# A change to a kernel

A Trainium2 kernel in raw Bass. Each change is traced through the code before it is run; then its result is given, and at the end why.

## The inputs

From the reference program:

~~~python
D_MODEL = 1024
BATCH = 1
SEQ = 1024
DEPTH = 2
DEC_BATCH = 8
DEC_SEQ = 1
PAST_LEN = 256
PAGE_SIZE = 128
N_A_LAYERS = DEPTH // 2
N_B_LAYERS = DEPTH - N_A_LAYERS
GROUP_SIZE = 16
N_GROUPS = D_MODEL // GROUP_SIZE
STATE_DIM = 64
N_HEADS = 8
HEAD_DIM = D_MODEL // N_HEADS // 2
ROT_DIM = HEAD_DIM // 4
ROPE_THETA = 500000.0
D_FF = ((8 * D_MODEL // 3 + 255) // 256) * 256
Q_BLOCK = 128
EPS = 1e-5
NEG = -1e30
kernel_name = "yoco_s5_diffattn_step"
~~~

The reference program's inputs, by name, type and shape:

~~~text
x_prompt: float32 [1, 1024, 1024]
x_sample: float32 [8, 1, 1024]
cache_k: float32 [20, 128, 8, 2, 64]
cache_v: float32 [20, 128, 8, 128]
state_ssm_re: float32 [1, 8, 64, 64]
state_ssm_im: float32 [1, 8, 64, 64]
page_table: int32 [8, 2]
mix_norm: float32 [2, 1024]
ffn_norm: float32 [2, 1024]
kv_norm: float32 [1024]
final_norm: float32 [1024]
ssm_a_re: float32 [1, 64, 64]
ssm_a_im: float32 [1, 64, 64]
ssm_log_dt: float32 [1, 64]
ssm_b_re: float32 [1, 64, 64, 16]
ssm_b_im: float32 [1, 64, 64, 16]
ssm_c_re: float32 [1, 64, 16, 64]
ssm_c_im: float32 [1, 64, 16, 64]
ssm_d: float32 [1, 1024]
glu_w_a: float32 [1, 1024, 1024]
glu_w_b: float32 [1, 1024, 1024]
w_q: float32 [1, 1024, 1024]
w_k: float32 [1024, 1024]
w_v: float32 [1024, 1024]
lambda_q1: float32 [1, 64]
lambda_k1: float32 [1, 64]
lambda_q2: float32 [1, 64]
lambda_k2: float32 [1, 64]
subln: float32 [1, 128]
w_o: float32 [1, 1024, 1024]
ffn_w_gate: float32 [2, 1024, 2816]
ffn_w_up: float32 [2, 1024, 2816]
ffn_w_down: float32 [2, 2816, 1024]
~~~

## The kernel

This version passes the check below. Parts that the changes do not touch are left out, as marked.

~~~python
import math
from contextlib import ExitStack
import numpy as np
import concourse.bass as bass
from concourse import mybir
F32 = mybir.dt.float32
F32R = mybir.dt.float32r
BF16 = mybir.dt.bfloat16
I32 = mybir.dt.int32
ALU = mybir.AluOpType
ACT = mybir.ActivationFunctionType
AXX = mybir.AxisListType.X
ds = bass.ds
P = 128
DM = 1024
KT = DM // P
SEQ = 1024
NS = 8
T = SEQ + NS
NC = 3
CW = T // NC
TB = CW // 4
# ... lines 23 to 32 left out
NG = 64
ST = 64
L = 8
NB = SEQ // L
PAIRS = NG // 2
PARTS = 4
PP = PAIRS // PARTS
GP = NG // PARTS
KQ = KT // PARTS
NW = 9
NJ, NI = 16, 8
NN = NW + NJ + NI
BW = NS + NB
HW_ = NS + 1 + NB
UW = 2 * NS + NB
# ... lines 48 to 65 left out
def build(nc, d):
    ctx = ExitStack()
    with ctx:
        top = [((nc.sbuf_base + 31) // 32) * 32]
        def place(name, shape, dt, at=None):
            size = int(np.prod(shape[1:])) * (2 if dt == BF16 else 4)
            size = (size + 31) // 32 * 32
            if at is None:
                at = top[0]
                top[0] += size
                return nc.alloc_sbuf_tensor_at(name, shape, dt, offset=at)
            off = at[0]
            at[0] += size
            assert at[0] <= at[1], (name, at)
            return nc.alloc_sbuf_tensor_at(name, shape, dt, offset=off)
        def sem(name):
            return ctx.enter_context(nc.semaphore(name))
        X_AT = top[0]
        X = place("X", [P, KT, T], F32)
        RAW_AT = top[0]
# ... lines 86 to 97 left out
        std = place("std", [P, NC, 4], F32)
        rstd = place("rstd", [P, NC, 4], F32)
# ... lines 100 to 117 left out
        act_hi = place("act_hi", [P, KT, T], F32R)
        act_lo = place("act_lo", [P, KT, T], F32R)
        HID_AT = top[0]
        hid_hi = place("hid_hi", [P, 2, 2, T], F32R)
        hid_lo = place("hid_lo", [P, 2, 2, T], F32R)
# ... lines 123 to 125 left out
        sq = place("sq", [P, 3, CW], F32, misc)
        acc = place("acc", [P, NC, CW], F32, misc)
        tmp = place("tmp", [P, 4, CW], F32, misc)
        R = place("R", [P, T], F32, misc)
        gate = place("gate", [P, NC, CW], F32, misc)
        Z = nc.alloc_sbuf_tensor_at("Z", [P, KT, T], F32, offset=HID_AT)
        Y = nc.alloc_sbuf_tensor_at("Y", [P, KT, T], F32, offset=ACT_AT)
        rx = [X_AT, X_AT + KT * T * 4]
        sinT = place("sinT", [P, PAIRS, NN], F32, rx)
        cosT = place("cosT", [P, PAIRS, NW], F32, rx)
        W_p = [place(f"W_{n}", [P, PP, L, 16], F32, rx) for n in ("rr", "ii", "ri", "ir")]
        b_in = place("b_in", [P, 2, PAIRS, 16], F32, rx)
        c_in = place("c_in", [P, 2, PAIRS, 16], F32, rx)
        negid = place("negid", [P, P], F32, rx)
# ... lines 140 to 149 stand in the diff
        d32 = place("d32", [32, 2, PAIRS], F32, ra)
        delta = place("delta", [32, 16], F32, ra)
        gb = place("gb", [P, PAIRS, 16], F32, ra)
        stdb = place("stdb", [P, UW], F32, ra)
        Rb = place("Rb", [P, UW], F32, ra)
        decay = place("decay", [P, PAIRS, NW], F32, ra)
        A_re = place("A_re", [P, PAIRS, NW], F32, ra)
# ... lines 157 to 185 stand in the diff
        re_ = [HID_AT, MISC_AT]
        stage = place("stage", [P, 4, T], F32, re_)
        roped = place("roped", [P, 2, T], F32, re_)
        rtmp = gate[:].rearrange("p n t -> p (n t)")
        cosr = place("cosr", [P, T], F32, re_)
        sinr = place("sinr", [P, T], F32, re_)
        rf = [ACT_AT, HID_AT]
        kh = place("kh", [P, 2, SEQ], F32, rf)
        qz = place("qz", [P, 2, 2, SEQ], F32, rf)
        vT = nc.alloc_sbuf_tensor_at("vT", [P, 2, SEQ], F32, offset=RAW_AT)
        vtok = place("vtok", [P, 2, KT, P], F32, rf)
        prob = place("prob", [P, 2, 2, SEQ], F32, rf)
        wmix = place("wmix", [P, 2, SEQ], F32, rf)
        wT = place("wT", [P, 2, SEQ], F32, rf)
        junk = place("junk", [P, P], F32, rf)
        O = nc.alloc_sbuf_tensor_at("O", [P, NH, KT, P], F32, offset=HID_AT)
# ... lines 202 to 209 left out
        oS = nc.alloc_sbuf_tensor_at("oS", [P, NS, NH], F32, offset=HID_AT + NH * KT * P * 4)
        assert HID_AT + (NH * KT * P + NS * NH) * 4 <= MISC_AT
# ... lines 212 to 214 left out
        wpad = nc.alloc_sbuf_tensor_at("wpad", [P, NPG, NS, NH, NS], F32, offset=RAW_AT + 8192)
        vpg = nc.alloc_sbuf_tensor_at("vpg", [P, 4, DM], F32, offset=MISC_AT)
        pair = [ctx.enter_context(nc.psum_tensor(f"pair{i}", [P, 1024], F32)) for i in range(4)]
        bank = [pair[i // 2][:, (i % 2) * 512:(i % 2) * 512 + 512] for i in range(8)]
        const0_in, const_in, b_loaded = sem("const0_in"), sem("const_in"), sem("b_loaded")
        x_in = [sem(f"x_in{n}") for n in range(NC)]
        w_in = [sem(f"w_in{r}") for r in range(4)]
        w_split, w_used = sem("w_split"), sem("w_used")
        w_hi_done = sem("w_hi_done")
# ... lines 224 to 228 left out
        xb_in = [sem(f"xb_in{j}") for j in range(XCH)]
        nb_sq, nb_ss, nb_std = sem("nb_sq"), sem("nb_ss"), sem("nb_std")
        s5_act = sem("s5_act")
        s5_pad = sem("s5_pad")
        s5_small = sem("s5_small")
        s5_zero = sem("s5_zero")
        s5_w, s5_g = sem("s5_w"), sem("s5_g")
        s5_sum, s5_sin, s5_sq, s5_cb, s5_sb = (sem(x) for x in ("s5_sum", "s5_sin", "s5_sq", "s5_cb", "s5_sb"))
        s5_bb, s5_bp = sem("s5_bb"), sem("s5_bp")
        s5_t, s5_rt, s5_k, s5_kc = (sem(x) for x in ("s5_t", "s5_rt", "s5_k", "s5_kc"))
        s5_v, s5_vs, s5_vsc, s5_h, s5_fin = (sem(x) for x in ("s5_v", "s5_vs", "s5_vsc", "s5_h", "s5_fin"))
        s5_y, s5_gelu = sem("s5_y"), sem("s5_gelu")
        s5_ti = sem("s5_ti")
        z_in = [sem(f"z_in{i}") for i in range(3)]
        t_in, z_out, ssm_out = (sem(x) for x in ("t_in", "z_out", "ssm_out"))
        z_hi, z_lo = sem("z_hi"), sem("z_lo")
        gl_ready, gl_sig, gl_mul, gl_done = (sem(x) for x in ("gl_ready", "gl_sig", "gl_mul", "gl_done"))
        gu_ready, gu_silu, hid_tmp, hid_hi_s, hid_lo_s = (
            sem(x) for x in ("gu_ready", "gu_silu", "hid_tmp", "hid_hi_s", "hid_lo_s"))
        dn_ready, dn_added = sem("dn_ready"), sem("dn_added")
        kv_ready, kv_evicted, kv_roped = sem("kv_ready"), sem("kv_evicted"), sem("kv_roped")
        kv_out = [sem(f"kv_out{i}") for i in range(4)]
        rope_in, rope_out = sem("rope_in"), sem("rope_out")
        lam_done = sem("lam_done")
        hd_in = [sem(f"hd_in{i}") for i in range(2)]
        a_vt, a_v, a_s, a_max, a_exp, a_mix = (sem(x) for x in ("a_vt", "a_v", "a_s", "a_max", "a_exp", "a_mix"))
        a_r, a_tr, a_wt, a_o, a_oa, a_oc = (sem(x) for x in ("a_r", "a_tr", "a_wt", "a_o", "a_oa", "a_oc"))
# ... lines 256 to 275 left out
        def cs(n):
            return slice(n * CW, (n + 1) * CW)
# ... lines 278 to 301 left out
        def _(sp):
# ... lines 303 to 309 left out
            for j in range(XCH):
                g0 = (j % 2) * (GP // 2)
                sp.dma_start(ublk[j // 2][:, g0:g0 + GP // 2, :], d["x_b"][:, j * (GP // 2):(j + 1) * (GP // 2), :]
                             ).then_inc(xb_in[j], 16)
                if j == 0:
# ... lines 315 to 319 left out
                    const(h0[:], d["s_h0"])
            const(ones[:], d["c_ones"])
            const(gains[:], d["gains"])
            const(identb[:], d["c_identb"])
            const(maskb[:], d["c_maskb"])
            for j in range(4):
                const(lamv[:, j, :], d["lam"][j:j + 1, :].to_broadcast([P, HD]))
            const(gsub[:], d["subln"])
            const(sel[:], d["c_sel"])
            const(pairsel[:], d["c_pairsel"])
            const(evenodd[:], d["c_evenodd"])
# ... lines 331 to 345 stand in the diff
                for n in range(L):
                    for g2 in range(2):
                        sp.dma_start(TM[16 * n:16 * n + 16, :, g2, (L - 1 - n) * 16:P],
                                     Kc[16 * g2:16 * g2 + 16, :, 0:(n + 1) * 16]).then_inc(t_in, 16)
                if q == PARTS - 1:
                    sp.wait_ge(t_in, 256 * PARTS)
                    sp.wait_ge(s5_sb, PARTS)
# ... lines 353 to 372 stand in the diff
                        sp.wait_ge(w_split, b * 4 + (first + r - 3))
                        sp.dma_start(w_raw[:, r, :],
                                     d["w"][ds(b * 4 + (first + r), 1)].rearrange("o p n -> (o p) n")
                                     ).then_inc(w_in[r], 16)
            load_units(4, SEG1)
            for x in range(4):
                sp.wait_ge(kv_out[x], n_out[x])
            sp.wait_ge(rope_out, 64)
            sp.wait_ge(kv_evicted, 6 * 3 * KT // 2)
# ... lines 382 to 384 left out
            def load_head(h, par):
                for c in range(2):
                    rows = slice(64 * c, 64 * c + 64)
                    for dst, src in ((kh[rows, par, :], k_v), (qz[rows, par, c, :], q_v)):
                        sp.dma_start(dst,
                                     src[ds(h, 1), c, :, :, 0:SEQ].rearrange("o m j t -> (o m) j t")
                                     ).then_inc(hd_in[par], 16)
                sp.dma_start(vT[:, par, :], d["vt"][ds(h, 1), :, 0:SEQ].rearrange("o e t -> (o e) t")
# ... lines 393 to 433 left out
            for n in range(NC):
                sp.wait_ge(y_done, 8 * n + 8)
                sp.dma_start(d["y_t"].rearrange("(k p) t -> p k t", p=P)[:, :, cs(n)], Y[:, :, cs(n)]
                             ).then_inc(y_out, 16)
            sp.wait_ge(y_out, 16 * NC)
            sp.wait_ge(ssm_out, 32)
        @block.gpsimd
        def _(pool):
            g = nc.gpsimd
            def split(u, r, q, first):
                pool.wait_ge(w_in[r], q * 16 + 16)
                if not first:
                    pool.wait_ge(w_used, u - 2)
                    settle(pool)
                g.tensor_copy(w_hi[:, r, :], w_raw[:, r, :]).then_inc(w_hi_done, 1)
                pool.wait_ge(w_hi_done, u + 1)
                settle(pool)
                g.tensor_tensor(w_lo[:, r, :], w_raw[:, r, :], w_hi[:, r, :].bitcast(F32), ALU.subtract
                                ).then_inc(w_split, 1)
            def split_units(first, last):
                with pool.Fori(first // 4, last // 4) as b:
                    for r in range(4):
                        split(b * 4 + r, r, b, False)
            g.memset(bpad[:], 0.0).then_inc(s5_pad, 1)
# ... lines 458 to 464 stand in the diff
            split_units(4, SEG1)
            pool.wait_ge(kv_ready, 9 * KT // 2)
            pool.wait_ge(w_split, SEG1)
            g.memset(qz[64:P, :, 0, :], 0.0).then_inc(q_zero, 1)
            pool.wait_ge(q_zero, 1)
            g.memset(qz[0:64, :, 1, :], 0.0).then_inc(q_zero, 1)
            pool.wait_ge(q_zero, 2)
            with pool.Fori(0, NS // 2) as bb:
                for par in range(2):
# ... lines 474 to 486 left out
        def _(act):
            a = nc.scalar
            def square(v, i, k, n):
                if v or i >= 3:
                    act.wait_ge(nm_add, i + (24 * v - 2))
                a.activation(sq[:, n if v == 1 else i % 3, :], X[:, k, cs(n)], ACT.Square).then_inc(nm_sq, 1)
# ... lines 493 to 496 left out
            def row(v, n):
                act.wait_ge(nm_bc, 3 * v + n + 1)
                a.activation(R[:, cs(n)], bank[6][:, 0:CW], ACT.Copy).then_inc(nm_r, 1)
            def high(w, first, last):
                for i in range(first, last):
                    n, k = i // KT, i % KT
                    act.wait_ge(at_tmp, 24 * w + i + 1)
                    a.activation(act_hi[:, k, cs(n)], tmp[:, i % 4, :], ACT.Copy).then_inc(at_hi, 1)
# ... lines 505 to 523 left out
            a.activation(sinT[:, :, 0:NW], sinT[:, :, 0:NW], ACT.Sin, scale=SIN_SCALE)
            a.activation(cosT[:], cosT[:], ACT.Sin, scale=SIN_SCALE).then_inc(s5_act, 1)
            for j in range(XCH):
                g0 = (j % 2) * (GP // 2)
# ... lines 528 to 532 left out
                a.activation(sqb[:, j % 2], ublk[j // 2][:, g0:g0 + GP // 2, :], ACT.Square).then_inc(nb_sq, 1)
            act.wait_ge(nb_ss, XCH)
            a.activation(stdb[:], bank[6][:, 0:UW], ACT.Sqrt, scale=1.0 / DM, bias=eps_t[:]).then_inc(nb_std, 1)
            def tables(q):
                CB, SB = CBs[q % 2], SBs[q % 2]
                flat = [x[:].rearrange("p a i j -> p (a i j)") for x in (CB, SB, CBt)]
                act.wait_ge(s5_sum, q + 1)
# ... lines 540 to 549 left out
            def padded(q):
# ... lines 551 to 555 left out
                for g2 in range(2):
                    rows = slice(64 * g2, 64 * g2 + 64)
                    last = a.activation(bpad[rows, q % 2, :, :, g2, :], bbar[rows, q % 2, 0:2], ACT.Copy)
                last.then_inc(s5_bp, 1)
            def turned(q):
                if q:
                    act.wait_ge(s5_vs, q)
                for r in range(4):
                    act.wait_ge(s5_t, 4 * q + r + 1)
                    a.activation(RT[:, 2 * r:2 * r + 2, :, :].rearrange("p a c n -> p (a c n)"),
                                 bank[4 + r], ACT.Copy).then_inc(s5_rt, 1)
            def samples(q):
                act.wait_ge(s5_vs, q + 1)
                if q >= 2:
                    act.wait_ge(s5_h, 2 * (q - 1))
                a.activation(vsb[:, q % 2].rearrange("p a x b -> p (a x b)"), bank[7][:, 0:2 * PP * NS], ACT.Copy
                             ).then_inc(s5_vsc, 1)
            def kernel_out(q):
                if q:
                    act.wait_ge(t_in, 256 * q)
                for r in range(2):
# ... lines 577 to 586 stand in the diff
                                 ACT.Gelu_apprx_tanh).then_inc(s5_gelu, 1)
            padded(0)
            tables(0)
            turned(0)
# ... lines 591 to 612 stand in the diff
                act.wait_ge(gl_done, m * 3 + (GL0 + n + 1))
                act.wait_ge(nm_add, m * 3 + (24 + n - 2))
                settle(act)
                a.activation(sq[:, n, :], X[:, ds(m, 1), cs(n)].rearrange("p o t -> p (o t)"), ACT.Square
                             ).then_inc(nm_sq, 1)
            with act.Fori(0, KT - 1) as m:
                for n in range(NC):
                    glu(m, n)
            def ffn_gate(f, tile, base):
                t = tile % 2
                par = (tile // 2) % 2
                for n in range(NC):
                    i = base + (3 * tile + n)
                    act.wait_ge(gu_ready, i + 1)
                    a.activation(gate[:, n, :], bank[2 * n][:, 0:CW], ACT.Silu).then_inc(gu_silu, 1)
                    act.wait_ge(hid_tmp, i + 1)
                    a.activation(hid_hi[:, par, t, cs(n)], tmp[:, n, :], ACT.Copy).then_inc(hid_hi_s, 1)
# ... lines 630 to 660 left out
            for tt in range(3 * KT):
                if tt % 2 == 0:
# ... lines 663 to 667 left out
                    for n in range(NC):
                        act.wait_ge(kv_ready, 3 * p + n + 1)
                        for x in range(2):
                            a.activation(stage[:, slots[tt + x][0], cs(n)], bank[2 * n + x][:, 0:CW], ACT.Copy,
# ... lines 672 to 674 left out
                slot, rot = slots[tt]
                which, m = (d["kt"], d["vt"], d["qt"])[tt // KT], tt % KT
                if not rot:
                    act.wait_ge(kv_evicted, 6 * (tt // 2) + 6)
                    act.dma_start(which[m], stage[:, slot, :]).then_inc(kv_out[slot], 16)
                    seen[slot] += 16
# ... lines 681 to 685 left out
            a.activation(qrow[:].rearrange("b c m j -> b m c j"),
                         pair[3][0:NS, :].rearrange("b (m c j) -> b m c j", m=8, c=HC), ACT.Copy
# ... lines 688 to 690 left out
            def v_rows(h, par):
                act.wait_ge(a_vt, h + 1)
                a.activation(vtok[:, par].rearrange("p b e -> p (b e)"), pair[2][:], ACT.Copy).then_inc(a_v, 1)
            def evict(v, c):
# ... lines 695 to 698 left out
                a.activation(wT[:, c % 2, 0:n], pair[2][:, 0:n], ACT.Copy).then_inc(a_wt, 1)
# ... lines 700 to 720 left out
            def rms(first, last):
                act.wait_ge(a_oa, last + 1)
                a.activation(orst[:, first:last], oss[:, first:last], ACT.Sqrt, scale=1.0 / P, bias=eps_t[:]
# ... lines 724 to 735 left out
            def head_high(h):
                act.wait_ge(on_tr, h + 1)
                a.activation(act_hi[:, h, 0:SEQ], pair[h % 2][:], ACT.Copy, scale=gsub[:]).then_inc(on_hi, 1)
            head_high(0)
            act.wait_ge(d_w, 1)
            a.activation(wtok[:].rearrange("p a b -> p (a b)"), bank[5][:, 0:192], ACT.Copy).then_inc(d_wc, 1)
# ... lines 742 to 746 left out
            a.activation(orow, pair[2][0:NS, :], ACT.Copy).then_inc(d_row, 1)
# ... lines 748 to 751 left out
            a.activation(act_hi[:, :, SEQ:T].rearrange("p h b -> p b h"), oS[:], ACT.Copy).then_inc(d_hi, 1)
# ... lines 753 to 756 left out
            for p in range(KT // 2 - 1):
                for n in range(NC):
# ... lines 759 to 763 left out
        def _(dve):
# ... lines 765 to 767 left out
            def add_square(v, i, n, wait=None):
                dve.wait_ge(nm_sq, i + (24 * v + 1))
                if wait is not None:
                    dve.wait_ge(nm_add, wait)
                slot = n if v == 1 else i % 3
                tt(acc[:, n, :], acc[:, n, :], sq[:, slot, :], ALU.add).then_inc(nm_add, 1)
# ... lines 774 to 786 left out
            def scaled(out, k, n, g, sl=None, view=lambda x: x):
                cols = cs(n) if sl is None else sl
                return v_.scalar_tensor_tensor(out, view(X[:, k, cols]), gains[:, g, k:k + 1], view(R[:, cols]),
                                               ALU.mult, ALU.mult)
            def normalise(v, w, g, first, last):
                def low(i):
                    dve.wait_ge(at_hi, 24 * w + i + 1)
                    n, k = i // KT, i % KT
                    tt(act_lo[:, k, cs(n)], tmp[:, i % 4, :], act_hi[:, k, cs(n)].bitcast(F32), ALU.subtract
                       ).then_inc(at_lo, 1)
                for i in range(first, last):
# ... lines 798 to 818 left out
            def norm_after_down(f, v, normal):
# ... lines 820 to 823 left out
                for q in range(24):
                    dve.wait_ge(dn_ready, base + (q + 1))
                    x = X[:, q % 8, cs(q // 8)]
                    tt(x, x, bank[q % 6][:, 0:CW], ALU.add).then_inc(dn_added, 1)
# ... lines 828 to 856 left out
            S9, SN = [P, PAIRS, NW], [P, PAIRS, NN]
            tt(decay[:], bc(lam, 2, S9), bc(nvec[:, 0:NW], 1, S9), ALU.mult).then_inc(s5_small, 1)
# ... lines 859 to 874 left out
            c.step(v_.tensor_scalar(pl[:, :, 0:NW], ph[:, :, 0:NW], 0.25, None, ALU.add))
            c.step(v_.tensor_scalar(cw, pl[:, :, 0:NW], MAGIC, MAGIC, ALU.add, ALU.subtract))
            tt(cw, pl[:, :, 0:NW], cw, ALU.subtract).then_inc(s5_small, 1)
            dve.wait_ge(s5_act, 3)
            c.add(tt(A_re[:], decay[:], cosT[:], ALU.mult))
            c.add(tt(A_im[:], decay[:], sinT[:, :, 0:NW], ALU.mult))
            c.add(v_.scalar_tensor_tensor(A_ni[:], sinT[:, :, 0:NW], -1.0, decay[:], ALU.mult, ALU.mult))
# ... lines 882 to 896 left out
            W4, B3 = [P, PP, L, 16], [P, PP, 16]
            S4, G4 = [P, PP, NI, NJ], [P, PP, NW, 16]
            def angles(q):
                pr = slice(q * PP, q * PP + PP)
                if q >= 2:
                    dve.wait_ge(s5_h, 2 * (q - 1))
                tt(CBs[q % 2][:], bc(sinT[:, pr, NW + NJ:NN], 3, S4), bc(sinT[:, pr, NW:NW + NJ], 2, S4), ALU.add
                   ).then_inc(s5_sum, 1)
# ... lines 905 to 908 left out
            def powers(q):
                pr = slice(q * PP, q * PP + PP)
                G_re, G_im = G_r[q % 2], G_i[q % 2]
                if q >= 2:
                    dve.wait_ge(s5_y, 8 * (q - 1))
                c_r, c_i = (bc(c_in[:, x, pr, :], 2, G4) for x in range(2))
                ar, ai = (bc(x[:, pr, :], 3, G4) for x in (A_re, A_im))
                c.add(tt(G_re[:], c_r, ar, ALU.mult))
                c.step(tt(G_t[:], c_i, ai, ALU.mult))
                tt(G_re[:], G_re[:], G_t[:], ALU.subtract).then_inc(s5_g, 1)
                c.add(tt(G_im[:], c_r, bc(A_ni[:, pr, :], 3, G4), ALU.mult))
                dve.wait_ge(s5_g, 2 * q + 1)
                c.step(tt(G_t[:], c_i, ar, ALU.mult))
                tt(G_im[:], G_im[:], G_t[:], ALU.subtract).then_inc(s5_g, 1)
                dve.wait_ge(s5_g, 2 * q + 2)
            def weights(q):
                pr, bb = slice(q * PP, q * PP + PP), bbar[:, q % 2]
# ... lines 926 to 936 left out
                if q:
                    dve.wait_ge(s5_t, 4 * q)
                ar, ai = bc(A_re[:, pr, 0:L], 3, W4), bc(A_im[:, pr, 0:L], 3, W4)
# ... lines 940 to 943 left out
            def states(q):
                pr, Hq = slice(q * PP, q * PP + PP), H[q % 2]
                CB, SB = CBs[q % 2], SBs[q % 2]
                dve.wait_ge(s5_vsc, q + 1)
                for x in range(2):
                    tt(hs[:, x, pr, :], hs[:, x, pr, :], vsb[:, q % 2, :, x, :], ALU.add)
                if q >= 2:
                    dve.wait_ge(s5_y, 8 * (q - 1))
                for x in range(2):
                    v_.tensor_copy(Hq[:, x, :, 0:NS], h0[:, x, pr, :])
                    v_.memset(Hq[:, x, :, NS:NS + 1], 0.0)
                dve.wait_ge(s5_sb, q + 1)
                for m in range(2):
                    dve.wait_ge(s5_v, 2 * q + m + 1)
                    if q or m:
                        dve.wait_ge(s5_h, 2 * q + m)
                    am = slice(4 * m, 4 * m + 4)
# ... lines 961 to 970 left out
                    for pp in range(4 * m, 4 * m + 4):
                        for x in range(2):
                            row = Vp[:, x, pp, :]
                            c.add(v_.tensor_tensor_scan(row, decay[:, q * PP + pp, NW - 1:NW].to_broadcast([P, NB]),
# ... lines 975 to 977 left out
                    g0, g1 = Vp[:, 0, am, :], Vp[:, 1, am, :]
                    h_r, h_i = (Hq[:, x, am, NS + 1:HW_] for x in range(2))
                    c.add(tt(h_r, g0, cb, ALU.mult))
                    c.add(tt(tw[:, 0], g1, sb_, ALU.mult))
                    c.add(tt(h_i, g0, sb_, ALU.mult))
                    c.step(tt(tw[:, 1], g1, cb, ALU.mult))
                    c.add(tt(h_r, h_r, tw[:, 0], ALU.subtract))
                    tt(h_i, h_i, tw[:, 1], ALU.add).then_inc(s5_h, 1)
                dve.wait_ge(s5_h, 2 * q + 2)
                for x in range(2):
                    last = v_.tensor_copy(fin[:, x, pr, :], Hq[:, x, :, HW_ - 1:HW_])
                if q == PARTS - 1:
                    last.then_inc(s5_fin, 1)
            def inputs(q):
                tt(ublk[q][:], ublk[q][:], bc(Rb[:], 1, [P, GP, UW]), ALU.mult).then_inc(u_done, 1)
            dve.wait_ge(b_loaded, 48)
            c.add(tt(b_in[:], b_in[:], bc(gb[:], 1, [P, 2, PAIRS, 16]), ALU.mult))
# ... lines 995 to 1003 left out
            S8 = [P, PAIRS, NS]
            s8 = Vp[:].rearrange("p x a n -> p (x a n)")[:, 0:PAIRS * NS].rearrange("p (a n) -> p a n", n=NS)
            a1r, a1i = bc(A_re[:, :, 1], 2, S8), bc(A_im[:, :, 1], 2, S8)
            c.add(tt(hs[:, 0], a1r, h0[:, 0], ALU.mult))
            c.add(tt(s8, a1i, h0[:, 1], ALU.mult))
            c.step(tt(d32[:, 0], d32[:, 0], d32[:, 1], ALU.mult))
            c.step(tt(hs[:, 0], hs[:, 0], s8, ALU.subtract))
            c.add(tt(hs[:, 1], a1r, h0[:, 1], ALU.mult))
            c.add(tt(s8, a1i, h0[:, 0], ALU.mult))
            dve.wait_ge(s5_pad, 2)
            c.add(tt(dI[0:32], bc(delta[:], 1, [32, PAIRS, 16]), bc(d32[:, 0], 2, [32, PAIRS, 16]), ALU.mult))
            c.sync()
            tt(hs[:, 1], hs[:, 1], s8, ALU.add).then_inc(s5_small, 1)
# ... lines 1017 to 1019 left out
            for q in range(PARTS):
                states(q)
                if q + 1 < PARTS:
                    powers(q + 1)
                if q + 2 < PARTS:
                    weights(q + 2)
                    angles(q + 2)
                    inputs(q + 2)
                if q + 1 < PARTS:
                    sines(q + 1)
            lv = lamv[:].rearrange("p (a b) n -> p a b n", a=2)
            c.step(tt(lv[:, :, 0, :], lv[:, :, 0, :], lv[:, :, 1, :], ALU.mult))
            c.add(v_.tensor_scalar(gsub[:], gsub[:], 1.0 - LAM_INIT, None, ALU.mult))
# ... lines 1033 to 1038 stand in the diff
                tt(act_lo[:, k, SEQ:T], Z[:, k, SEQ:T], act_hi[:, k, SEQ:T].bitcast(F32), ALU.subtract
                   ).then_inc(z_lo, 1)
            def glu(m, n, last=False):
                dve.wait_ge(gl_sig, m * 3 + (n + 1))
                if last and n == 2:
                    dve.wait_ge(at_lo, KT)
                tt(tmp[:, n, :], bank[2 * n][:, 0:CW], gate[:, n, :], ALU.mult).then_inc(gl_mul, 1)
                dve.wait_ge(gl_mul, m * 3 + (n + 1))
                x = X[:, ds(m, 1), cs(n)].rearrange("p o t -> p (o t)")
                tt(x, x, tmp[:, n, :], ALU.add).then_inc(gl_done, 1)
# ... lines 1049 to 1051 left out
            for n in range(NC):
                dve.wait_ge(x_in[n], 16)
            with dve.Fori(0, KT - 1) as m:
                for n in range(NC):
                    glu(m, n)
            def hidden(tile, base):
                for n in range(NC):
# ... lines 1059 to 1062 left out
                    tt(tmp[:, n, :], gate[:, n, :], bank[2 * n + 1][:, 0:CW], ALU.mult).then_inc(hid_tmp, 1)
                    dve.wait_ge(hid_hi_s, i + 1)
                    h = (slice(None), (tile // 2) % 2, tile % 2, cs(n))
                    tt(hid_lo[h], tmp[:, n, :], hid_hi[h].bitcast(F32), ALU.subtract).then_inc(hid_lo_s, 1)
            def down(base):
                for q in range(24):
                    dve.wait_ge(dn_ready, base + (q + 1))
                    x = X[:, q % 8, cs(q // 8)]
                    tt(x, x, bank[(6 + q) % 8][:, 0:CW], ALU.add).then_inc(dn_added, 1)
            def ffn(f, v, normal):
                hidden(0, 66 * f)
                hidden(1, 66 * f)
                with dve.Fori(0, (NIT - 1) // 2) as b:
                    for half in range(2):
                        hidden(2 + 2 * half, b * 12 + 66 * f)
                        hidden(3 + 2 * half, b * 12 + 66 * f)
                        down(b * 48 + (24 * half + 264 * f))
                norm_after_down(f, v, normal)
            norm_after(1, 0, 2, lambda n: glu(KT - 1, n, True))
            ffn(0, 2, lambda first, last: normalise(2, 1, 4, first, last))
            for kvq_tile in range(3 * KT):
                if kvq_tile == 2 * KT - 2:
                    for n in range(NC):
# ... lines 1086 to 1089 left out
                slot = slots[kvq_tile][0]
                if slots[kvq_tile][1]:
                    if m == 0:
                        continue
                    x1, x2 = stage[:, slots[kvq_tile - 1][0], :], stage[:, slot, :]
# ... lines 1095 to 1102 left out
                    v_.tensor_copy(keep[:, 0:2, :], roped[:, :, SEQ:T]).then_inc(d_smp, 2)
                    v_.memset(dsc[:, 2:3], 0.0).then_inc(kv_roped, 1)
                else:
                    v_.tensor_copy(keep[:, m, :], stage[:, slot, SEQ:T]).then_inc(d_smp, 1)
# ... lines 1107 to 1170 left out
            def head_low(h):
                dve.wait_ge(on_hi, h + 1)
                v_.scalar_tensor_tensor(act_lo[:, h, 0:SEQ], pair[h % 2][:], gsub[:],
                                        act_hi[:, h, 0:SEQ].bitcast(F32), ALU.mult, ALU.subtract).then_inc(on_lo, 1)
# ... lines 1175 to 1198 left out
            tt(act_lo[:, :, SEQ:T].rearrange("p h b -> p b h"), oS[:],
               act_hi[:, :, SEQ:T].bitcast(F32).rearrange("p h b -> p b h"), ALU.subtract).then_inc(d_lo, 1)
            clear_sums(3)
            def out_pair(p, n):
                dve.wait_ge(op_ready, 3 * p + n + 1)
                for x in range(2):
                    o = X[:, 2 * p + x, cs(n)]
                    tt(o, o, bank[2 * n + x][:, 0:CW], ALU.add).then_inc(op_added, 1)
# ... lines 1207 to 1210 left out
            for p in range(KT // 2 - 1):
                for n in range(NC):
                    out_pair(p, n)
            norm_after(3, 3, 3, lambda n: out_pair(KT // 2 - 1, n))
            def final(first, last):
                for i in range(first, last):
                    n, k = i // KT, i % KT
                    dve.wait_ge(nm_r, 3 * 4 + n + 1)
                    scaled(Y[:, k, cs(n)], k, n, 5).then_inc(y_done, 1)
            ffn(1, 4, final)
        @block.tensor
        def _(pe):
# ... lines 1223 to 1231 left out
                              ones[:, 0:1], True, True)
                last.then_inc(nm_ss, 1)
            def spread(v, n):
                pe.wait_ge(nm_diag, 3 * v + n + 1)
                if v or n:
                    pe.wait_ge(nm_r, 3 * v + n)
                for j in range(4):
                    last = mm(bank[6][:, j * TB:(j + 1) * TB], ones[0:TB, :], diag[:, j, :], True, True)
                last.then_inc(nm_bc, 1)
            def norm_beside(v, items):
# ... lines 1242 to 1249 stand in the diff
                    if first and k == 0:
                        ins.then_inc(w_used, 1)
# ... lines 1252 to 1259 stand in the diff
                    beside[n, 0]()
                dense(bank[2 * n + 1][:, 0:CW], (u + 1) % 4, n, act_hi, act_lo).then_inc(ready, 1)
                if (n, 1) in beside:
                    beside[n, 1]()
            pe.wait_ge(const0_in, n_const[0])
            pe.wait_ge(const_in, n_const[1])
            for j in range(XCH):
                pe.wait_ge(nb_sq, j + 1)
                for g in range(GP // 2):
                    last = mm(bank[6][:, 0:UW], blk1[:], sqb[:, j % 2, g, :], j == 0 and g == 0,
                              j == XCH - 1 and g == GP // 2 - 1)
                last.then_inc(nb_ss, 1)
            def inputs(q):
# ... lines 1273 to 1278 left out
                if q >= 2:
                    pe.wait_ge(s5_gelu, 8 * (q - 1))
                for r in range(4):
# ... lines 1282 to 1286 left out
                    last.then_inc(s5_t, 1)
# ... lines 1288 to 1291 left out
                for m in range(2):
                    for pp in range(4):
                        for x in range(2):
                            for g2 in range(2):
                                pi = 4 * m + pp
                                last = mm(bank[2 * m + x][64 * g2:64 * g2 + 64, pp * NB:(pp + 1) * NB],
                                          RT[:, pi, x, 64 * g2:64 * g2 + 64], ublk[q][:, 2 * pi + g2, 2 * NS:UW],
                                          True, True)
                    last.then_inc(s5_v, 1)
                for pi in range(PP):
                    for x in range(2):
                        for g2 in range(2):
                            last = mm(bank[7][64 * g2:64 * g2 + 64, (2 * pi + x) * NS:(2 * pi + x + 1) * NS],
                                      RT[:, pi, x, 64 * g2:64 * g2 + 64], ublk[q][:, 2 * pi + g2, 0:NS], True, True)
                last.then_inc(s5_vs, 1)
            def kernels(q):
                G_re, G_im = G_r[q % 2], G_i[q % 2]
                pe.wait_ge(s5_g, 2 * q + 2)
# ... lines 1310 to 1312 left out
                for r in range(2):
                    if q:
                        pe.wait_ge(s5_gelu, 8 * (q - 1) + r + 5)
                    for x in range(4):
                        pi = 4 * r + x
                        out = bank[4 + r][0:32, x * P:(x + 1) * P]
                        mm(out, bpad[:, q % 2, 0, pi].rearrange("p g h -> p (g h)"),
                           G_re[:, pi, 0:L, :].rearrange("p n h -> p (n h)"), True, False)
                        mm(out[:, 0:16], ident[:, 0:32], dI[:, q * PP + pi, :], False, False)
                        last = mm(out, bpad[:, q % 2, 1, pi].rearrange("p g h -> p (g h)"),
                                  G_im[:, pi, 0:L, :].rearrange("p n h -> p (n h)"), False, True)
                    last.then_inc(s5_k, 1)
            def outputs_s5(q):
                G_re, G_im, Hq = G_r[q % 2], G_i[q % 2], H[q % 2]
                pe.wait_ge(t_in, 256 * q + 256)
                if q + 1 < PARTS:
                    pe.wait_ge(s5_vsc, q + 2)
                for it in range(4):
                    pe.wait_ge(s5_h, 2 * q + it // 2 + 1)
                    if it >= 2:
                        pe.wait_ge(s5_gelu, 8 * q + 2 * it - 2)
                    at = 4 + 2 * (it % 2)
                    for y in range(2):
                        pi = 2 * it + y
                        for Gx, x in ((G_re, 0), (G_im, 1)):
                            for g2 in range(2):
                                rows = slice(64 * g2, 64 * g2 + 64)
                                t_.matmul(bank[at + g2][:, y * BW:(y + 1) * BW],
                                          Gx[rows, pi, 1:NW, :].rearrange("p n h -> p (n h)"), Hq[rows, x, pi, 0:BW],
                                          start=y == 0 and x == 0, stop=False, skip_group_check=True)
                    for g2 in range(2):
                        for y in range(2):
                            pi = 2 * it + y
                            last = t_.matmul(bank[at + g2][:, y * BW:(y + 1) * BW], TM[:, pi, g2, :],
                                             ublk[q][:, 2 * pi + g2, NS:UW], start=False, stop=y == 1,
                                             skip_group_check=True)
                        last.then_inc(s5_y, 1)
            inputs(0)
            kernels(0)
            for q in range(PARTS):
                if q + 1 < PARTS:
                    inputs(q + 1)
# ... lines 1355 to 1366 stand in the diff
            glu(KT // 2 - 1, 0)
            last_chunks, first_chunks = norm_beside(1, (22, 23))
            glu(KT // 2 - 1, 1, last_chunks)
            def ffn(f, w, first_chunks, v):
                u0, hb, db = (U_FFN0, U_FFN1)[f], 66 * f, DN0 + 264 * f
                def gate_up(b, u, tile, spare, beside={}):
                    pe.wait_ge(w_split, b * 12 + (u + 2))
                    for n in range(NC):
                        if tile == 0:
# ... lines 1376 to 1378 left out
                        if spare is not None:
                            pe.wait_ge(dn_added, b * 48 + (db + spare(n)))
                        pair_of_units(n, u, gu_ready, beside)
                def down(b, u, i):
                    pe.wait_ge(w_split, b * 12 + (u + 2))
                    for q in range(24):
# ... lines 1385 to 1391 left out
                        down_tile(bank[(6 + q) % 8][:, 0:CW], u, i, q)
                def down_tile(out, u, i, q):
                    n, j = q // 8, q % 8
                    for t in range(2):
                        wh, wl = (x[:, (u + t) % 4, j * P:(j + 1) * P] for x in (w_hi, w_lo))
                        hh, hl = (x[:, i % 2, t, cs(n)] for x in (hid_hi, hid_lo))
# ... lines 1398 to 1405 left out
                def down_last(u, i):
                    pe.wait_ge(w_split, u + 2)
                    for q in range(24):
# ... lines 1409 to 1411 left out
                        down_tile(bank[q % 6][:, 0:CW], u, i, q)
# ... lines 1413 to 1422 left out
                for b in range((NIT - 1) // 2):
                    for half in range(2):
                        u = u0 + 4 + 6 * half
                        for t in range(2):
                            spare = (lambda n: 24 * half - 4 + 2 * n)
                            gate_up(b, u + 2 * t, 2 + 2 * half + t, spare if t == 0 else None)
                        down(b, u + 4, half)
                down_last(u0 + 4 + 60, NIT - 1)
            ffn(0, 0, first_chunks, 2)
            def projections(b, x, w=0, beside={}):
                pe.wait_ge(w_split, b * 4 + (U_KVQ + x + 2))
                for n in range(NC):
# ... lines 1435 to 1438 left out
                    pair_of_units(n, U_KVQ + x, kv_ready, beside)
# ... lines 1440 to 1553 left out
            for p in range(KT // 2):
                pe.wait_ge(w_split, U_O + 2 * p + 2)
                for n in range(NC):
                    pe.wait_ge(op_added, OP0 + 6 * (p - 1) + 2 * n + 2)
                    pair_of_units(n, U_O + 2 * p, op_ready, last_chunks if p == KT // 2 - 1 else {}, p > 0)
# ... lines 1559 to 1561 left out
def constants():
    f = np.float32
    nvec = np.concatenate([np.arange(NW), L * np.arange(NJ), L * NJ * np.arange(NI)]).astype(f)
    p = np.arange(P)
    inv = (f(500000.0) ** (-np.arange(0, ROT, 2, dtype=f) / f(ROT))).astype(f)
    pos = np.concatenate([np.arange(SEQ), np.full(NS, NPG * PAGE)]).astype(f)
# ... lines 1568 to 1604 left out
def kernel(x_prompt, x_sample, cache_k, cache_v, state_ssm_re, state_ssm_im, page_table,
# ... lines 1606 to 1613 left out
    def by_state(x):
        x = x.reshape((PAIRS, P) + x.shape[2:])
        return np.moveaxis(x, 1, 0)
    def by_pair(x):
        return x.reshape(PAIRS, 32).T
    def by_block(prompt, sample):
        rows = np.zeros((L, 16, NG, UW), np.float32)
        rows[0, :, :, 0:NS] = sample.reshape(NS, NG, 16).transpose(2, 1, 0)
        rows[L - 1, :, :, NS:2 * NS] = rows[0, :, :, 0:NS]
        rows[..., 2 * NS:] = prompt.reshape(NB, L, NG, 16)[:, ::-1].transpose(1, 3, 2, 0)
        return rows.reshape(P, NG, UW)
    are, aim, ldt = np_(ssm_a_re)[0], np_(ssm_a_im)[0], np_(ssm_log_dt)[0]
    arrays = {
        "x_t": np.concatenate([np_(x_prompt)[0].T, np_(x_sample)[:, 0].T], axis=1),
# ... lines 1628 to 1646 left out
    outs = {"kt": (KT, P, T), "vt": (KT, P, T), "y_t": (DM, T), "ssm_p": (P, 2, PAIRS, 1),
            "ssm_s": (P, 2, PAIRS, NS)}
    scratch = {"z": (DM, T), "qt": (KT, P, T), "qrow": (NS, DM)}
# ... lines 1650 to 1661 left out
    k = r["kt"].reshape(KT, NH, 2, 8, T).transpose(4, 1, 2, 0, 3).reshape(T, NH, 2, HD)
    v = r["vt"].transpose(2, 0, 1)
    y = r["y_t"].T
    def states(x, n):
        return x.reshape(P, PAIRS, n).transpose(2, 1, 0).reshape(1, n, NG, ST)
    sp_, ss = r["ssm_p"], r["ssm_s"]
    return (y[None, :SEQ], y[SEQ:, None], k[None, :SEQ], v[None, :SEQ], states(sp_[:, 0], 1), states(sp_[:, 1], 1),
            k[SEQ:, None], v[SEQ:, None], states(ss[:, 0], NS), states(ss[:, 1], NS))
~~~

## The check

Each version is built for the chip and then run in the instruction-level simulator with its race detector on. The run must end, and the outputs must be finite and agree with the reference within bounds. A version can fail by a data race, a semaphore race, a deadlock, NaN or inf, wrong values, a read of memory that it has not written, or a refusal by the build. The simulator fills memory that was never written with NaN and refuses most reads of bytes that still belong to an earlier tile.

## Change 1, to the kernel above

~~~diff
--- before.py
+++ after.py
@@ -140,10 +140,7 @@
         blk1 = place("blk1", [P, P], F32, rx)
         ra = [ACT_AT, HID_AT]
         a_in = place("a_in", [P, 3, PAIRS], F32, ra)
-        h0 = place("h0", [P, 2, PAIRS, NS], F32, ra)
-        hs = place("hs", [P, 2, PAIRS, NS], F32, ra)
         vsb = place("vsb", [P, 2, PP, 2, NS], F32, ra)
-        fin = place("fin", [P, 2, PAIRS, 1], F32, ra)
         one_t = place("one_t", [P, 1], F32, ra)
         nvec = place("nvec", [P, NN], F32, ra)
         sm = place("sm", [P, 16, PAIRS], F32, ra)
@@ -157,29 +154,36 @@
         A_im = place("A_im", [P, PAIRS, NW], F32, ra)
         A_ni = place("A_ni", [P, PAIRS, NW], F32, ra)
         bbar = place("bbar", [P, 2, 3, PP, 16], F32, ra)
-        H = [place(f"H{i}", [P, 2, PP, HW_], F32, ra) for i in range(2)]
-        ublk2 = place("ublk2", [P, GP, UW], F32, ra)
+        rw = [RAW_AT + 16384, RAW_AT + 3 * 16384]
+        H = [place(f"H{i}", [P, 2, PP, HW_], F32, x) for i, x in ((0, ra), (1, rw))]
+        ublk0 = place("ublk0", [P, GP, UW], F32, ra)
+        ublk1 = place("ublk1", [P, GP, UW], F32, ra)
         rb = [HID_AT, END]
         assert PP * 2 * P <= KQ * T
         RT = place("RT", [P, PP, 2, P], F32, rb)
+        rb[0] = HID_AT + KQ * T * 4
         sqb = nc.alloc_sbuf_tensor_at("sqb", [P, 2, GP // 2, UW], F32, offset=rb[0])
         Vp = place("Vp", [P, 2, PP, NB], F32, rb)
         tw = place("tw", [P, 2, 4, NB], F32, rb)
+        ublk2 = place("ublk2", [P, GP, UW], F32, rb)
+        zblk = place("zblk", [P, GP, BW], F32, rb)
         TM = place("TM", [P, PP, 2, P], F32, rb)
-        zblk = place("zblk", [P, GP, BW], F32, rb)
-        ublk3 = place("ublk3", [P, GP, UW], F32, rb)
         dI = place("dI", [P, PAIRS, 16], F32, rb)
         G_t = place("G_t", [P, PP, NW, 16], F32, rb)
-        rw = [RAW_AT + 16384, RAW_AT + 3 * 16384]
-        G_r = [place(f"G_re{i}", [P, PP, NW, 16], F32, x) for i, x in ((0, rw), (1, ra))]
-        G_i = [place(f"G_im{i}", [P, PP, NW, 16], F32, x) for i, x in ((0, rw), (1, ra))]
-        ublk = [place(f"ublk{i}", [P, GP, UW], F32, rw) for i in range(2)] + [ublk2, ublk3]
+        G_r = [place(f"G_re{i}", [P, PP, NW, 16], F32, x) for i, x in ((0, ra), (1, rw))]
+        G_i = [place(f"G_im{i}", [P, PP, NW, 16], F32, x) for i, x in ((0, ra), (1, rw))]
+        ublk = [ublk0, ublk1, ublk2, place("ublk3", [P, GP, UW], F32, rw)]
         bpad = place("bpad", [P, 2, 2, PP, 2, 16], F32, rw)
         rc = [RAW_AT, RAW_AT + 16384]
         Kc = place("Kc", [32, PP, P], F32, rc)
         CBt = place("CBt", [P, PP, NI, NJ], F32, rc)
         CBs = [place(f"CB{i}", [P, PP, NI, NJ], F32, x) for i, x in ((0, rc), (1, ra))]
         SBs = [place(f"SB{i}", [P, PP, NI, NJ], F32, x) for i, x in ((0, rc), (1, ra))]
+        rs = [HID_AT - 2 * 2048 - 256, HID_AT]
+        assert ra[0] <= rs[0]
+        h0 = place("h0", [P, 2, PAIRS, NS], F32, rs)
+        hs = place("hs", [P, 2, PAIRS, NS], F32, rs)
+        fin = place("fin", [P, 2, PAIRS, 1], F32, rs)
         rd = [HID_AT, MISC_AT]
         ph = place("ph", [P, PAIRS, NN], F32, rd)
         pl = place("pl", [P, PAIRS, NN], F32, rd)
@@ -331,15 +335,15 @@
             const(eye8[:], d["c_eye8"])
             const(ptab[:], d["page_table"])
             z_v = d["z"].rearrange("(q g h) t -> q h g t", q=PARTS, g=GP)
+            z_k = d["z"].rearrange("(k p) t -> p k t", p=P)
+            def store_z(q, g0, g1, done):
+                sp.wait_ge(s5_gelu, done)
+                for s in range(L):
+                    sp.dma_start(z_v[q, :, g0:g1, s * NB:(s + 1) * NB], zblk[16 * s:16 * s + 16, g0:g1, NS:BW]
+                                 ).then_inc(z_out, 16)
+                sp.dma_start(z_v[q, :, g0:g1, SEQ:T], zblk[0:16, g0:g1, 0:NS]).then_inc(z_out, 16)
             sp.wait_ge(s5_zero, 1)
             for q in range(PARTS):
-                if q == PARTS - 1:
-                    sp.wait_ge(s5_t, 4 * PARTS)
-                    sp.wait_ge(s5_sum, PARTS)
-                    sp.wait_ge(s5_g, 2 * PARTS)
-                    for n in range(NC):
-                        sp.dma_start(X[:, :, cs(n)], d["x_t"].rearrange("(k p) t -> p k t", p=P)[:, :, cs(n)]
-                                     ).then_inc(x_in[n], 16)
                 sp.wait_ge(s5_kc, 2 * q + 2)
                 if q:
                     sp.wait_ge(s5_y, 8 * q)
@@ -353,20 +357,24 @@
                     sp.wait_ge(s5_h, 2 * (PARTS - 1))
                     for r in range(4):
                         sp.dma_start(w_raw[:, r, :], d["w"][r]).then_inc(w_in[r], 16)
+                    sp.wait_ge(z_out, 144 * (PARTS - 1))
+                    sp.wait_ge(s5_vs, PARTS)
+                    sp.dma_start(Z[:, 0:2], z_k[:, 0:2]).then_inc(z_in[0], 16)
                     sp.wait_ge(s5_fin, 1)
+                    sp.dma_start(Z[:, 2:6], z_k[:, 2:6]).then_inc(z_in[1], 16)
                     sp.dma_start(d["ssm_p"], fin[:]).then_inc(ssm_out, 16)
                     sp.dma_start(d["ssm_s"], hs[:]).then_inc(ssm_out, 16)
-                    sp.wait_ge(z_out, 144 * (PARTS - 1))
-                    sp.dma_start(Z[:, 0:4], d["z"].rearrange("(k p) t -> p k t", p=P)[:, 0:4]).then_inc(z_in[0], 16)
-                sp.wait_ge(s5_gelu, 8 * q + 8)
-                for s in range(L):
-                    sp.dma_start(z_v[q, :, :, s * NB:(s + 1) * NB], zblk[16 * s:16 * s + 16, :, NS:BW]
-                                 ).then_inc(z_out, 16)
-                sp.dma_start(z_v[q, :, :, SEQ:T], zblk[0:16, :, 0:NS]).then_inc(z_out, 16)
-            sp.wait_ge(z_out, PARTS * 9 * 16)
-            for x in (1, 2):
-                k = slice(2 * x + 2, 2 * x + 4)
-                sp.dma_start(Z[:, k], d["z"].rearrange("(k p) t -> p k t", p=P)[:, k]).then_inc(z_in[x], 16)
+                if q < PARTS - 1:
+                    store_z(q, 0, GP, 8 * q + 8)
+                else:
+                    store_z(q, 0, GP // 2, 8 * q + 4)
+                    store_z(q, GP // 2, GP, 8 * q + 8)
+            for x in range(2):
+                sp.wait_ge(z_out, 144 * (PARTS + x))
+                sp.dma_start(Z[:, 6 + x:7 + x], z_k[:, 6 + x:7 + x]).then_inc(z_in[2], 16)
+            for n in range(NC):
+                sp.dma_start(X[:, :, cs(n)], d["x_t"].rearrange("(k p) t -> p k t", p=P)[:, :, cs(n)]
+                             ).then_inc(x_in[n], 16)
             def load_units(first, last):
                 with sp.Fori(0, (last - first) // 4) as b:
                     for r in range(4):
@@ -458,7 +466,7 @@
             g.memset(dI[:], 0.0).then_inc(s5_pad, 1)
             g.memset(TM[:], 0.0).then_inc(s5_zero, 1)
             pool.wait_ge(s5_h, 2 * PARTS)
-            pool.wait_ge(s5_y, 8 * (PARTS - 1))
+            pool.wait_ge(s5_y, 8 * PARTS)
             pool.wait_ge(s5_k, 2 * PARTS)
             for r in range(4):
                 split(r, r, 0, True)
@@ -577,10 +585,10 @@
                     act.wait_ge(s5_k, 2 * q + r + 1)
                     a.activation(Kc[:, 4 * r:4 * r + 4, :].rearrange("p a n -> p (a n)"), bank[4 + r][0:32, :], ACT.Copy
                                  ).then_inc(s5_kc, 1)
-            def gelu(q):
-                if q:
+            def gelu(q, first, last):
+                if q and not first:
                     act.wait_ge(z_out, 144 * q)
-                for r in range(8):
+                for r in range(first, last):
                     act.wait_ge(s5_y, 8 * q + r + 1)
                     a.activation(zblk[:].rearrange("p (a y) n -> p a y n", y=2)[:, 2 * (r // 2):2 * (r // 2) + 2, r % 2, :],
                                  bank[4 + r % 4][:, 0:2 * BW].rearrange("p (a n) -> p a n", a=2),
@@ -591,22 +599,28 @@
             samples(0)
             kernel_out(0)
             tables(1)
+            def z_high(k):
+                act.wait_ge(z_in[0 if k < 2 else 1 if k < 6 else 2], 32 if k == 7 else 16)
+                a.activation(act_hi[:, k, 0:SEQ].rearrange("p (b s) -> p b s", s=L),
+                             Z[:, k, 0:SEQ].rearrange("p (s b) -> p b s", s=L), ACT.Copy)
+                a.activation(act_hi[:, k, SEQ:T], Z[:, k, SEQ:T], ACT.Copy).then_inc(z_hi, 1)
             for q in range(PARTS):
                 if q + 1 < PARTS:
                     padded(q + 1)
                     turned(q + 1)
                     samples(q + 1)
-                gelu(q)
+                gelu(q, 0, 4)
+                if q == PARTS - 1:
+                    act.wait_ge(s5_fin, 1)
+                    z_high(0)
+                    z_high(1)
+                gelu(q, 4, 8)
                 if q + 1 < PARTS:
                     kernel_out(q + 1)
                 if q + 2 < PARTS:
                     tables(q + 2)
-            act.wait_ge(ssm_out, 32)
-            for k in range(KT):
-                act.wait_ge(z_in[max(k // 2 - 1, 0)], 16)
-                a.activation(act_hi[:, k, 0:SEQ].rearrange("p (b s) -> p b s", s=L),
-                             Z[:, k, 0:SEQ].rearrange("p (s b) -> p b s", s=L), ACT.Copy)
-                a.activation(act_hi[:, k, SEQ:T], Z[:, k, SEQ:T], ACT.Copy).then_inc(z_hi, 1)
+            for k in range(2, KT):
+                z_high(k)
             def glu(m, n):
                 act.wait_ge(gl_ready, m * 3 + (n + 1))
                 a.activation(gate[:, n, :], bank[2 * n + 1][:, 0:CW], ACT.Sigmoid).then_inc(gl_sig, 1)
@@ -1033,6 +1047,8 @@
             v_.reduce_sum(lamt[:, 0:2], lv[:, :, 0, :], axis=AXX).then_inc(lam_done, 1)
             for k in range(KT):
                 dve.wait_ge(z_hi, k + 1)
+                if k == KT - 2:
+                    dve.wait_ge(ssm_out, 32)
                 tt(act_lo[:, k, 0:SEQ].rearrange("p (b s) -> p b s", s=L),
                    Z[:, k, 0:SEQ].rearrange("p (s b) -> p b s", s=L),
                    act_hi[:, k, 0:SEQ].bitcast(F32).rearrange("p (b s) -> p b s", s=L), ALU.subtract)
@@ -1242,8 +1258,10 @@
                 return ({(1, 0): lambda: sums(v, 0, items[0]), (1, 1): lambda: spread(v, 0),
                          (2, 0): lambda: sums(v, 1, items[1]), (2, 1): lambda: spread(v, 1)},
                         {(0, 0): lambda: sums(v, 2, 24), (0, 1): lambda: spread(v, 2)})
-            def dense(out, slot, n, rhs_hi, rhs_lo, first=False):
+            def dense(out, slot, n, rhs_hi, rhs_lo, first=False, arrive=None):
                 for k in range(KT):
+                    if arrive is not None:
+                        pe.wait_ge(arrive, k + 1)
                     wh, wl = (w[:, slot, k * P:(k + 1) * P] for w in (w_hi, w_lo))
                     ah, al = rhs_hi[:, k, cs(n)], rhs_lo[:, k, cs(n)]
                     ins = mm(out, wh, ah, k == 0, False)
@@ -1252,8 +1270,8 @@
                     mm(out, wh, al, False, False)
                     last = mm(out, wl, ah, False, k == KT - 1)
                 return last
-            def pair_of_units(n, u, ready, beside={}, release=True):
-                last = dense(bank[2 * n][:, 0:CW], u % 4, n, act_hi, act_lo, n == 0 and release)
+            def pair_of_units(n, u, ready, beside={}, release=True, arrive=None):
+                last = dense(bank[2 * n][:, 0:CW], u % 4, n, act_hi, act_lo, n == 0 and release, arrive)
                 if n == NC - 1:
                     last.then_inc(w_used, 1)
                 if (n, 0) in beside:
@@ -1355,12 +1373,11 @@
                 outputs_s5(q)
                 if q + 1 < PARTS:
                     kernels(q + 1)
-            pe.wait_ge(z_lo, KT)
             def glu(i, half, beside={}):
                 pe.wait_ge(w_split, i * 4 + (2 * half + 2))
                 for n in range(NC):
                     pe.wait_ge(gl_done, i * 6 + (GL0 + 3 * half - 3 + n + 1))
-                    pair_of_units(n, 2 * half, gl_ready, beside)
+                    pair_of_units(n, 2 * half, gl_ready, beside, arrive=z_lo if (i, half, n) == (0, 0, 0) else None)
             for i in range(KT // 2 - 1):
                 for half in range(2):
                     glu(i, half)
~~~

### Trace

1. Hunks in order.
- Hunks 1-2: h0, hs, fin move to `rs`, the last 4352 bytes below HID_AT. H[1] moves from `ra` to `rw`. ublk0/1 move to `ra`, ublk3 to `rw`, ublk2 to `rb`. G_r[0]/G_i[0] go to `ra`, G_r[1]/G_i[1] to `rw`. RT alone fills Z tiles 0-1; the rest of `rb` starts at HID_AT + 8256.
- SP: the X load moves to the end; Z comes in as tiles 0:2, 2:6, 6, 7; the last part's z store is split in halves; z_out and z_in[2] counts change.
- Pool: `s5_y` wait goes from 24 to 32.
- ACT: gelu takes a range, and z_high(0), z_high(1) run between the halves of the last part.
- DVE: the `ssm_out` wait is placed at k = 6.
- PE: the first dense waits on z_lo tile by tile.

2. Space. `ra` holds 66048 bytes. a_in 384, vsb 1024, one_t 32, nvec 160, sm 2048 give 3648. d32 256, delta 64, gb 2048, stdb and Rb 1152 give 7168. decay, A_re, A_im, A_ni take 4608 (11776), bbar 3072 (14848), H0 8768 (23616), ublk0/1 18432 (42048), G0 9216 (51264), CB1/SB1 8192 (59456). `rs` begins at 66048 - 4352 = 61696, so `assert ra[0] <= rs[0]` holds. h0 2048 + hs 2048 + fin 256 = 4352 fills `rs` exactly. `rw`: H1 8768 + G1 9216 + ublk3 9216 + bpad 4096 = 31296 of 32768. `rb` ends at HID_AT + 53312; hid (33024) plus the five printed misc tiles (22016) give 55040. The build finds room.

3. Early Z loads. Z[:, 0:2] covers HID_AT to +8256, which holds RT only (8192). `sp.wait_ge(s5_vs, PARTS)` follows every PE read of RT, since matmuls finish in program order. Z[:, 2:6] covers +8256 to +24768: Vp, tw (to 20544) and the head of ublk2. `sp.wait_ge(s5_fin, 1)` closes Vp and tw; `sp.wait_ge(s5_y, 8 * q)` with q = 3 gives 24, past the last use of ublk2 in part 2. The z rows of tiles 0-5 belong to parts 0-2, stored once z_out reaches 432. These loads are ordered.

4. Early act_hi writes. Tiles 0 and 1 cover `ra` 0 to 8256, over vsb, gb, Rb and most of decay (7168-8320). The DVE scan in states(3) reads decay; ACT waits `s5_fin` 1, which follows states(3). Reads by parts 0-2 are older. This closes.

5. hs, h0, fin under act_lo. Tile 6 of act_lo spans `ra` 57792-61920 and tile 7 reaches 66048, so `rs` at 61696 is met first at k = 6. `if k == KT - 2: dve.wait_ge(ssm_out, 32)` is both output DMAs in full. CB1 and SB1 under tiles 4-6 were last read by states(3) on the same engine, before its `s5_h` 8 wait. Closed.

6. H[1] under w_hi: who reads it last? Part 3 uses `Hq = H[q % 2]` = H[1], now at the start of `rw`, RAW_AT + 16384, length 8768. The w_raw/w_hi/w_lo placements are left out; rw's two 16384-byte blocks after the first, and Pool's waits for S5 consumers before the first split, agree with w_hi and w_lo lying there. On that layout H1 sits under w_hi rows 0, 1 and the start of 2.
 In states(3), DVE's last reads are after `dve.wait_ge(s5_h, 2 * q + 2)`, that is 8: `last = v_.tensor_copy(fin[:, x, pr, :], Hq[:, x, :, HW_ - 1:HW_])` for x = 0, 1. Only then does `last.then_inc(s5_fin, 1)` fire.

7. What does Pool wait for? `s5_h` 8, `s5_y` 32, `s5_k` 8, then `w_in[0]` 16, and it writes `g.tensor_copy(w_hi[:, r, :], ...)`. `s5_h` 8 fires on the h_i add, before the fin copies.
 Does `s5_y` 32 follow s5_fin by another path? PE at it = 2 waits s5_h 8 and s5_gelu 26; at it = 3 it waits s5_gelu 28. ACT gives 28 in `gelu(q, 0, 4)`, before its `act.wait_ge(s5_fin, 1)`. So s5_y 31 and 32 need no s5_fin.
 Does `w_in[0]` follow s5_fin? SP issues the four w_raw loads after s5_h 6, before `sp.wait_ge(s5_fin, 1)`. No.
 `s5_k` 8 comes from PE kernels(3), earlier still. Thus DVE's read of H1 column 136 and Pool's write of w_hi have no order. In the old layout H1 was in `ra`, whose overwrite waited for ssm_out, hence for fin. The raised s5_y wait covers PE's reads of H1, G1, ublk3 and bpad, but not this DVE read.

8. The split z store. For q = 3, `store_z(q, 0, GP // 2, 28)` and `store_z(q, GP // 2, GP, 32)` are both issued before SP waits z_out 144 * 4 = 576. From 432, the halves can add 288, so 576 can be reached by increments of both while a first-half store is unfinished. The Trainium skill's DMA page says completion is not FIFO per issuing engine and that two DMAs in flight on one semaphore let a wait pass early. Tile 6 of z could be read too soon.
 The same holds for z_in[2]: tiles 6 and 7 both add 16, nothing waits between beyond z_out 720, and `z_high(6)` waits 16. Tile 7's increments can help to meet it. This is a semaphore race, later in time than step 7.

9. X load moved. The removed waits are s5_t 16, s5_sum 4, s5_g 8. The load now follows z_out 720, hence s5_gelu 32 and s5_y 32, which PE reaches only after inputs(3), kernels(3) and states(3). `dve.wait_ge(x_in[n], 16)` still precedes the first glu add. Ordered.

10. Z tiles 6 and 7. Tile 6 lies at +24768 to +28896, inside ublk2; tile 7 reaches +33024 and crosses zblk from +29760, whose stores are complete at 720. PE's per-tile z_lo covers act_hi and act_lo, as z_lo follows z_hi; later n come after k = 7 has been waited for. Closed.

11. Weighing. Two faults stand: the unordered DVE read of H[1] against Pool's first w_hi write, present on every schedule as a missing order and first in the program's course; and the shared counts z_out and z_in[2], met after s5_gelu 32. The forecast is a data race on w_hi/H[1], with a semaphore race as the next likeliest report.

Verdict before the run: it fails with a data race (chance of passing: 4 in 100).

### Result

The version failed with a data race.

~~~text
RaceCondition: Single-core race (core 0)
WRITE(w_hi_51) without proper synchronization with prior op READ(H1_118) which is DVE instruction #318, but this WRITE is only synchronized with DVE instructions through #317.
Prior Instruction I-3477 : DVE TensorCopy wait:S[s5_h]>=8 out=[dt.float32@fin_144_set+24:[[64, 128], [1, 8]]] in=[dt.float32@H1_118_set+136:[[2192, 128], [137, 8]]] 
Current Instruction I-928 :  PL TensorCopy wait:S[w_in0]>=16 out=[dt.float32r@w_hi_51_set:[[4096, 128], [1, 1024]]] in=[dt.float32@w_raw_50_set:[[4096, 128], [1, 1024]]]  update:S[w_hi_done]++1
~~~

## Trying a fix

Steps 6 and 7 found it: DVE #318, the fin copy reading H1 column 136, against Pool's w_hi write I-928, ordered only through #317. Pool needs `s5_fin` 1, which closes both fin copies. Step 8's shared counts on `z_out` and `z_in[2]` are mended too.

~~~diff
--- before.py
+++ after.py
@@ -244,5 +244,5 @@
         s5_y, s5_gelu = sem("s5_y"), sem("s5_gelu")
         s5_ti = sem("s5_ti")
-        z_in = [sem(f"z_in{i}") for i in range(3)]
+        z_in = [sem(f"z_in{i}") for i in range(4)]
         t_in, z_out, ssm_out = (sem(x) for x in ("t_in", "z_out", "ssm_out"))
         z_hi, z_lo = sem("z_hi"), sem("z_lo")
@@ -368,9 +368,8 @@
                     store_z(q, 0, GP, 8 * q + 8)
                 else:
-                    store_z(q, 0, GP // 2, 8 * q + 4)
-                    store_z(q, GP // 2, GP, 8 * q + 8)
-            for x in range(2):
-                sp.wait_ge(z_out, 144 * (PARTS + x))
-                sp.dma_start(Z[:, 6 + x:7 + x], z_k[:, 6 + x:7 + x]).then_inc(z_in[2], 16)
+                    for x in range(2):
+                        store_z(q, x * (GP // 2), (x + 1) * (GP // 2), 8 * q + 4 * x + 4)
+                        sp.wait_ge(z_out, 144 * (PARTS + x))
+                        sp.dma_start(Z[:, 6 + x:7 + x], z_k[:, 6 + x:7 + x]).then_inc(z_in[2 + x], 16)
             for n in range(NC):
                 sp.dma_start(X[:, :, cs(n)], d["x_t"].rearrange("(k p) t -> p k t", p=P)[:, :, cs(n)]
@@ -467,4 +466,5 @@
             g.memset(TM[:], 0.0).then_inc(s5_zero, 1)
             pool.wait_ge(s5_h, 2 * PARTS)
+            pool.wait_ge(s5_fin, 1)
             pool.wait_ge(s5_y, 8 * PARTS)
             pool.wait_ge(s5_k, 2 * PARTS)
@@ -601,5 +601,5 @@
             tables(1)
             def z_high(k):
-                act.wait_ge(z_in[0 if k < 2 else 1 if k < 6 else 2], 32 if k == 7 else 16)
+                act.wait_ge(z_in[0 if k < 2 else 1 if k < 6 else k - 4], 16)
                 a.activation(act_hi[:, k, 0:SEQ].rearrange("p (b s) -> p b s", s=L),
                              Z[:, k, 0:SEQ].rearrange("p (s b) -> p b s", s=L), ACT.Copy)
~~~

`s5_fin` depends on no Pool split, so the new wait adds no cycle. The second half store now comes after `z_out` 576, and tiles 6 and 7 have a semaphore each. Tile 6 lands earlier, but over ublk2 alone, whose readers ended at `s5_y` 24; tile 7 still waits for 720. One more semaphore should fit. The remaining risk is a race in the moved layout on left-out lines, hidden so far by the first report. Chance of passing: 77 in 100.

The patched version passed the check.

The run confirms that the patched lines suffice together; it tested no hunk alone and was not on a chip, so the `z_in` and `z_out` mends are not proven needed. `s5_fin` cures the race and makes the `s5_h` wait beside it redundant. The wait inside the store loop over-orders: it gives up the overlap of the two half stores, which a `z_out`-like semaphore per half would keep.

## Why change 1 failed

The rule, from the message and the code: a semaphore orders only work up to the instruction that increments it. Before the change, `act.wait_ge(ssm_out, 32)` held back the overwrite of H[1].

On a chip the engines are independent and unsynced access is a hazard, by the Trainium skill's architecture page. Two short copies would likely finish before `s5_y` 32, so actual harm is unclear (not run).

The trace in hindsight. The forecast was right, and step 7 decided it. Recounting 61696, 8768, 31296, 53312, 26, 28, 576 and 720 agrees with the code. One clause of step 9 is too strong: `s5_y` 32 follows the `s5_h` 8 of states(3), not its `fin` copies, as step 7 shows. Its conclusion stands, because SP waits `s5_fin` 1 before it issues the X load. Step 6 guessed where `w_hi` lies, as its placement is left out; the message confirms that H[1] lies under row 0. Step 2's end of the `rb` region rests on left-out lines, and the build did succeed.

Step 8's second fault, the shared counts on `z_out` and `z_in[2]`, was not run to a report. The patched version does not have it: the second half's increments of `z_out` are ordered after the wait for 576, and `z_in[2]` and `z_in[3]` each count a single load.

To carry over. When a buffer moves under memory that another engine will overwrite, list its last access, read or write, on each engine and check that the overwriter's waits reach an increment on that access or on a later compute instruction or drain of the same engine (for a DMA, its full count), not merely the last compute step before it.
